# A change to a kernel

A Trainium2 kernel in Tile for eight cores. Each change is traced through the code before it is run; then its result is given, and at the end why.

## The inputs

From the reference program:

~~~python
D_MODEL = 1024
BATCH = 1
SEQ = 2048
DEPTH = 1
N_META = 16
D_MIX = D_MODEL
CONV_WIDTH = D_MIX // 4
HG_WIDTH = D_MIX // 2
HG_HEAD_DIM = 128
HG_HEADS = HG_WIDTH // HG_HEAD_DIM
POOL_WIDTH = D_MIX - CONV_WIDTH - HG_WIDTH
POOL_WINDOWS = (2, 4, 8, 16)
POOL_GROUPS = len(POOL_WINDOWS)
POOL_GROUP_DIM = POOL_WIDTH // POOL_GROUPS
SHORT_CONV_K = 3
FFN_CONV_K = 3
D_FF = 2816
CHUNK = 64
D_IN = 3 * CONV_WIDTH + 4 * HG_WIDTH + POOL_WIDTH
ALPHA = (2 * DEPTH) ** 0.25
BETA = (8 * DEPTH) ** -0.25
LN_EPS = 1e-5
RMS_EPS = 1e-6
F_FLOOR = 1e-30
SPLIT_SIZES = (CONV_WIDTH,) * 3 + (HG_WIDTH,) * 4 + (POOL_WIDTH,)
SPLIT_IDX = tuple(int(s) for s in np.cumsum(SPLIT_SIZES)[:-1])
kernel_name = "hymba_conv_hgrn2_pool_deepnorm"
_first_inputs = setup_float32
_narrow_inputs = setup_float32
~~~

The reference program's inputs, by name, type and shape, before any split over the cores:

~~~text
x: bfloat16 [1, 2048, 1024]
meta_tokens: bfloat16 [16, 1024]
hg_lower_bounds: bfloat16 [1, 512]
w_in: bfloat16 [1, 1024, 3072]
w_conv: bfloat16 [1, 256, 3]
w_pool: bfloat16 [1, 4, 64, 64]
pool_scale: bfloat16 [1, 256]
hg_norm_g: bfloat16 [1, 128]
w_o: bfloat16 [1, 1024, 1024]
ln1_g: bfloat16 [1, 1024]
ln1_b: bfloat16 [1, 1024]
w_up: bfloat16 [1, 1024, 5632]
w_ffn_conv: bfloat16 [1, 5632, 3]
b_ffn_conv: bfloat16 [1, 5632]
w_down: bfloat16 [1, 2816, 1024]
ln2_g: bfloat16 [1, 1024]
ln2_b: bfloat16 [1, 1024]
~~~

## The kernel

This version passes the check below. Parts that the changes do not touch are left out, as marked.

~~~python
import numpy as np
import ml_dtypes
import concourse.bass as bass
import concourse.tile as tile
from concourse import mybir
from concourse.libnrt import PhysicalAddress, get_dma_mask_from_physical, logical_to_physical_core_id
F32 = mybir.dt.float32
BF = mybir.dt.bfloat16
U8 = mybir.dt.uint8
ALU = mybir.AluOpType
ACTF = mybir.ActivationFunctionType
P = 128
HALO = 18
NT = 274
NY = 258
ALPHA = 2.0 ** 0.25
LN_EPS = 1e-5
RMS_EPS = 1e-6
F_FLOOR = 1e-30
WCOLS = 80
def input_shard_spec():
    return {}
def _core_table():
    t = np.zeros((8, P, WCOLS), np.float32)
    for c in range(8):
        for j in range(8):
            t[c, :, 16 + j] = 1.0 if j < c else 0.0
            t[c, :, 24 + j] = 0.0 if j < c else 1.0
        t[c, :64, 68] = 1.0 / 2
        t[c, 64:, 68] = 1.0 / 4
        t[c, :64, 69] = 1.0 / 8
        t[c, 64:, 69] = 1.0 / 15 if c == 0 else 1.0 / 16
        t[c, :64, 70] = 1.0 / 2
        t[c, 64:, 70] = 1.0 / 4
# ... lines 35 to 41 left out
def _masks():
    s = np.arange(P)[:, None]
    t = np.arange(P)[None, :]
    ms = [(s // 4 == t // 4) & (s <= t), (s // 16 == t // 16) & (s // 4 < t // 4), (s // 64 == t // 64) & (s // 16 < t // 16)]
    m = np.stack(ms, 1).astype(np.uint8)
    return np.repeat(m[:, :, None, :], 4, axis=2)
def _early_table():
    t = np.zeros((8, P, 34), np.float32)
    for c in range(8):
        if c:
            t[c, :HALO, :HALO] = np.eye(HALO)
            t[c, :, 18:34] = 8192.0
        else:
            t[c, HALO:HALO + 16, 2:18] = np.eye(16)
            t[c, :, 18:20] = 8192.0
    return t.astype(ml_dtypes.bfloat16)
def _rev(ap):
    dims = [list(d) for d in ap.ap]
    st, n = dims[-1]
    dims[-1] = [-st, n]
    return bass.AP(tensor=ap.tensor, offset=ap.offset + st * (n - 1), ap=dims)
def _address(logical, arm):
    return PhysicalAddress.from_phys(logical_to_physical_core_id(logical, arm.node_id_4), node_id=arm.node_id_4)
def _mask(src, dst, arm):
    return get_dma_mask_from_physical(logical_to_physical_core_id(src, arm.node_id_4), logical_to_physical_core_id(dst, arm.node_id_4))
def kernel(tc, ins, outs):
    nc = tc.nc
    out = outs[0]
    PSUM = bass.MemoryType.PSUM
    with (
        nc.allow_low_precision("bf16 compute"),
        tc.tile_pool(name="cst", bufs=1) as cst,
        tc.tile_pool(name="big", bufs=1) as big,
        tc.tile_pool(name="work", bufs=2) as work,
        tc.tile_pool(name="psum", bufs=8, space=PSUM) as psum,
    ):
        def ps(name):
            return psum.tile([P, 512], F32, tag="ps", name=name)
# ... lines 80 to 85 left out
        OFF_B, OFF_C, OFF_D = 49152, 98304, 114688
        x2 = ins["x"][0]
        ct = cst.tile([P, WCOLS], F32, name="ct")
        identt = cst.tile([P, P], BF, name="identt")
        onest = cst.tile([P, P], BF, name="onest")
        meant = cst.tile([P, P], BF, name="meant")
        aidentt = cst.tile([P, P], BF, name="aidentt")
        ident, ones, mean, aident = identt[:], onest[:], meant[:], aidentt[:]
        early = cst.tile([P, 34], BF, name="early")
        dg, hbig = early[0:HALO + 16, 0:18], early[:, 18:34]
        warm = cst.tile([P, P], BF, name="warm")
        nc.vector.memset(warm[:], 1.0)
        msk = cst.tile([P, 3, 512], U8, name="msk")
        xm = [big.tile([P, 1024], BF, offset=OFF_D + 2048 * i, name=f"xm{i}") for i in range(2)]
        xh = big.tile([HALO + 16, 1024], BF, offset=OFF_D + 4096, name="xh")
# ... lines 101 to 103 left out
        W = {}
        off = 0
        for nm, (c0, n) in cols.items():
            W[nm] = big.tile([P, 8, n], BF, offset=off, name=f"win_{nm}")
            off += 16 * n
        vecs = cst.tile([P, P], BF, name="vecs")
        fct = cst.tile([P, 384], BF, name="fct")
        nc.gpsimd.memset(vecs[:], 0.0)
        nc.gpsimd.memset(fct[:], 0.0)
        def load_w(nm, k0=0, k1=8, eng=nc.sync):
            c0, n = cols[nm]
            eng.dma_start(W[nm][:, k0:k1, :], w_in[:, k0:k1, c0:c0 + n])
        nc.gpsimd.dma_start(xh[HALO:HALO + 16, :], ins["meta_tokens"][:, :])
        nc.scalar.dma_start(identt[:], ident_d[:])
# ... lines 118 to 142 left out
        wpb = cst.tile([P, 2, P], BF, name="wpb")
# ... lines 144 to 149 left out
        nc.vector.memset(meant[:], 1.0 / 1024)
        nc.gpsimd.tensor_scalar(aident, ident, ALPHA, None, ALU.mult)
        zero = cst.tile([P, 1], F32, name="zero")
        nc.vector.memset(zero[:], 0.0)
        mhalf = cst.tile([P, 1], F32, name="mhalf")
        nc.vector.memset(mhalf[:], -0.5)
        epsr = cst.tile([P, 2], F32, name="epsr")
        nc.vector.memset(epsr[:, 0:1], RMS_EPS)
        nc.vector.memset(epsr[:, 1:2], LN_EPS)
        def region(start, end):
            at = [start]
            def alloc(name, shape, dtype):
                n = int(np.prod(shape[1:])) * mybir.dt.size(dtype)
                t = big.tile(shape, dtype, offset=at[0], name=name)
                at[0] += (n + 63) // 64 * 64
                assert at[0] <= end, (name, at[0] - end)
                return t
            return alloc
        E = mybir.EngineType
# ... lines 169 to 171 left out
        NB = 288
        fg = bt("fg", [P, 4, NB], F32)
        R = bt("R", [P, 4, 272], F32)
# ... lines 175 to 177 left out
        KB = [[dt(f"K{i}", [P, 4, NB], BF) for i in range(4)]]
# ... lines 179 to 206 left out
        def table_set(name, after):
            t = nc.scalar.preload_act_table_set(name)
            for a in after:
                tc.add_manual_dep(t.ins, a.ins.name, nosync, reason="table set follows the last user of the one before")
            return t
        def behind(inst, t):
            tc.add_manual_dep(inst.ins, t.ins.name, nosync, reason="uses the table set")
            return inst
        tw = ps("warm")
        def warmup(n):
            for _ in range(n):
                nc.tensor.matmul(tw[:].rearrange("p (a b) -> p a b", a=4), warm[:], warm[:].unsqueeze(1).to_broadcast([P, 4, P]), start=True, stop=True)
        xT = cst.tile([P, 8, NT], BF, name="xT")
        def xm_tr(T):
            c0 = HALO + T * P
            for k0, n in ((0, 2), (2, 2), (4, 4)):
                pt = psum.tile([P, n, P], BF, tag="ps", name="pt")
                for k in range(n):
                    nc.tensor.transpose(pt[:, k, :], xm[T][:, (k0 + k) * P:(k0 + k + 1) * P], ident)
                (nc.vector.tensor_copy if k0 < 4 else nc.scalar.copy)(xT[:, k0:k0 + n, c0:c0 + P], pt[:])
        nc.scalar.preload_act_table_set("sigmoid_and_others")
        with tc.manual_schedule(engines={E.PE}):
# ... lines 229 to 232 left out
            for k in range(8):
                nc.tensor.matmul(phv[:, k, :], xh[:, k * P:(k + 1) * P], dg, start=True, stop=True)
            nc.vector.tensor_copy(xT[:, :, 0:HALO], phv)
            xm_tr(1)
            warmup(1)
        A = [late("A0", [P, 4, NT], BF), late("A1", [P, 4, P + HALO], BF), late("A2", [P, 4, 32], BF)]
        for a in A:
            nc.gpsimd.memset(a[:], 0.0)
        def inproj(w, m, c0=0):
            t = ps("pin")
            for k in range(8):
                nc.tensor.matmul(t[:, c0:NT], W[w][:, k, m * P:(m + 1) * P], xT[:, k, c0:NT], start=(k == 0), stop=(k == 7))
            return t
# ... lines 246 to 248 left out
        for k0, k1 in ((0, 1), (1, 2), (2, 4), (4, 6), (6, 8)):
            for h in range(4):
                for k in range(k0, k1):
                    nc.tensor.matmul(tf[h][:, 0:NT], W["f"][:, k, h * P:(h + 1) * P], xT[:, k, :], start=(k == 0), stop=(k == 7))
                    if k == 0:
                        nc.tensor.matmul(tf[h][:, 0:16], ones, hbig, start=False, stop=False, skip_group_check=True)
        for h in range(4):
            sigs.append(nc.scalar.activation(fg[:, h, 0:NT], tf[h][:, 0:NT], ACTF.Sigmoid))
            sigs.append(nc.scalar.activation(K0[:, h, 0:NT], tf[h][:, 0:NT], ACTF.Sigmoid, scale=-1.0))
            nc.vector.tensor_scalar(fg[:, h, 0:NT], fg[:, h, 0:NT], F_FLOOR, None, ALU.max)
            nc.vector.tensor_tensor_scan(_rev(R[:, h, 0:271]), _rev(fg[:, h, 1:272]), zero[:].to_broadcast([P, 271]), 1.0, ALU.mult, ALU.add)
            nc.vector.tensor_mul(kd[:, h, 0:272], K0[:, h, 0:272], R[:, h, :])
# ... lines 261 to 271 left out
        def itok_mm(c):
            t = ps("pi")
            for k in range(8):
                nc.tensor.matmul(t[:], xT[:, k, 128 * c:128 * c + 128], W["i"][:, k, :], start=(k == 0), stop=(k == 7))
            nc.scalar.copy(itok[c][:], t[:])
        def kd_tr(c):
            t = psum.tile([P, 4, P], BF, tag="ps", name="ptk")
            for h in range(4):
                nc.tensor.transpose(t[:, h, :], kd[:, h, C0[c]:C0[c] + 128], ident)
            nc.scalar.copy(kdT[c][:], t[:])
# ... lines 282 to 284 left out
        ti = psum.tile([P, 4, P], BF, tag="ps", name="ti")
# ... lines 286 to 299 left out
        def ksteps(lev, u, nblk, dec):
            for j in (1, 2, 3):
                s = KB[lev][j - 1]
                d = KB[lev][j]
                if u < 16:
                    sv = s[:].rearrange("p h (n b) -> p (h n) b", b=4 * u)
                    dv = d[:].rearrange("p h (n b) -> p (h n) b", b=4 * u)
                    D_ = dec[:, :, j:j + 1].to_broadcast([P, nblk, j * u])
                    nc.vector.tensor_mul(dv[:, :, 0:j * u], sv[:, :, 0:j * u], D_)
                    nc.scalar.copy(dv[:, :, j * u:j * u + u], KB[lev][0][:].rearrange("p h (n b) -> p (h n) b", b=4 * u)[:, :, j * u:j * u + u])
                else:
                    sv = s[:, :, 0:256].rearrange("p h (n b) -> p h n b", b=4 * u)
                    dv = d[:, :, 0:256].rearrange("p h (n b) -> p h n b", b=4 * u)
                    D_ = dec[:, :, :, j:j + 1].to_broadcast([P, 4, 4, j * u])
                    nc.vector.tensor_mul(dv[:, :, :, 0:j * u], sv[:, :, :, 0:j * u], D_)
        def kcopy(lev, u, j):
            dv = KB[lev][j][:, :, 0:256].rearrange("p h (n b) -> p h n b", b=4 * u)
            sv = KB[lev][0][:, :, 0:256].rearrange("p h (n b) -> p h n b", b=4 * u)
            nc.gpsimd.tensor_copy(dv[:, :, :, j * u:j * u + u], sv[:, :, :, j * u:j * u + u])
# ... lines 319 to 332 left out
        def evac(lev, c, t, b, t0):
            n = 128 if c < 2 else 32
            r = slice(128 - n, 128)
            def v(x):
                x = x[:, :, 0:n]
                return x[:, :, t0:n] if b >= n else x.rearrange("p h (m b) -> p h m b", b=b)[:, :, :, t0:b]
            m = msk[r, lev, :].rearrange("p (h t) -> p h t", h=4)[:, :, 128 - n:128]
            t = t[r, 0:4 * n].rearrange("p (h t) -> p h t", h=4)
            nc.vector.copy_predicated(v(A[c][r]), v(m), v(t))
        vt = cst.tile([P, 4, 64], F32, name="vt")
        gs = late("gs", [P, 4, NY], BF)
        silus = []
        def gate(h):
            t = inproj("g", h, 16)
            silus.append(behind(nc.scalar.activation(gs[:, h, :], t[:, 16:NT], ACTF.Silu), t_silu))
        def block4(c):
            n, k0 = (128 if c < 2 else 32), C0[c]
            t0 = k0 + 128 - n
            t = ps("pA")
            for h in range(4):
                for j in range(4):
                    nc.tensor.matmul(t[:, h * n + j:(h + 1) * n:4], KB[0][j][:, h, k0:k0 + 128], Q[:, h, t0 + j:t0 + n:4], start=True, stop=True)
            evac(0, c, t, 128, 0)
        with tc.manual_schedule(engines={E.PE}):
# ... lines 357 to 369 left out
        def later(inst):
            tc.add_manual_dep(inst.ins, trig.ins.name, mybir.DependencyInfo(mybir.DependencyClass.Sync, mybir.DependencyReason.DATA), reason="weights queue behind the exchange")
        wo = big.tile([P, 8, 1024], BF, offset=OFF_C, name="wo")
        later(nc.sync.dma_start(wo[:], ins["w_o"][0].rearrange("(k p) n -> p k n", p=P)))
        w_up = ins["w_up"][0].rearrange("(k p) (g n) -> p k g n", p=P, g=2)
        WU = {}
        def load_up(c, o):
            WU[c] = big.tile([P, 8, 2, 256], BF, offset=o, name=f"wup{c}")
            for g in range(2):
                later(nc.sync.dma_start(WU[c][:, :, g, :], w_up[:, :, g, 256 * c:256 * c + 256]))
        for c in range(4):
            load_up(c, OFF_B + 8192 * c)
        l2g = cst.tile([P, 512], BF, name="l2g")
        l2b = cst.tile([P, 512], BF, name="l2b")
# ... lines 384 to 386 left out
        avg = cst.tile([P, 3, P], F32, name="avg")
        later(nc.sync.dma_start(avg[:], avg_d[:]))
        l2gq = cst.tile([P, 256], BF, name="l2gq")
        l2bq = cst.tile([P, 256], BF, name="l2bq")
# ... lines 391 to 393 left out
        with tc.manual_schedule(engines={E.PE}):
            block4(1)
            block4(2)
            pv_ = psum.tile([P, 4, P], BF, tag="ps", name="pv_")
# ... lines 398 to 404 left out
        def fcw(jj, tp):
            return vt[:, 1 + tp, jj:jj + 1]
        def wcv(m, tp):
            return vt[:, 1 + tp, 44 + m:45 + m]
# ... lines 409 to 413 left out
        yT = big.tile([P, 8, NY], BF, offset=0, name="yT")
        QC = dt("QC", [P, 4, HALO], BF)
        QF = dt("QF", [P, 4, 256], BF)
        QCF = dt("QCF", [P, 4, HALO], BF)
# ... lines 418 to 428 left out
        with tc.manual_schedule(engines={E.PE, E.DVE, E.Pool, E.Activation}):
            for c in range(3):
                n, k0 = (128 if c < 2 else 32), C0[c]
                t0 = k0 + 128 - n
                t = ps("pA")
                for h in range(4):
                    for j in (1, 2, 3):
                        o_ = t[:, h * n:(h + 1) * n].rearrange("p (m b) -> p m b", b=16)[:, :, 4 * j:4 * j + 4]
                        r_ = Q4[:, h, t0:t0 + n].rearrange("p (m b) -> p m b", b=16)[:, :, 4 * j:4 * j + 4]
                        nc.tensor.matmul(o_, KB[1][j - 1][:, h, k0:k0 + 128], r_, start=True, stop=True)
                evac(1, c, t, 16, 4)
            for j in (1, 2, 3):
# ... lines 441 to 470 left out
            nc.vector.tensor_mul(wgt[:], wgt[:], mk)
            def diag(eng, h, j):
                w_ = wgt[:, h, j:j + 1]
                if eng == 0:
                    nc.vector.tensor_scalar(dgm[:, min(h, 2), j, :], ident, w_, None, ALU.mult)
                elif eng == 1:
                    nc.scalar.mul(dgm[:, min(h, 2), j, :], ident, w_)
                else:
                    nc.gpsimd.tensor_scalar(dgm[:, min(h, 2), j, :], ident, w_, None, ALU.mult)
            pvs = []
            def pool_in(m):
                t = inproj("p", m)
                v = bt2(f"pv{m}", [P, NT], F32)
                nc.scalar.copy(v[:], t[:, 0:NT])
                pvs.append(v)
# ... lines 486 to 491 left out
            for h in range(4):
                nc.tensor.matmul(t[:, h * 32 + 16:h * 32 + 32], KB[2][0][:, h, 160:288], Q16[:, h, 272:288], start=True, stop=True)
            evac(2, 2, t, 128, 16)
            for c in range(2):
                c0 = 128 * c
                t = ps("pA")
                for h in range(4):
                    for j in (1, 2, 3):
                        o_ = t[:, h * 128:(h + 1) * 128].rearrange("p (m b) -> p m b", b=64)[:, :, 16 * j:16 * j + 16]
                        r_ = Q16[:, h, c0:c0 + 128].rearrange("p (m b) -> p m b", b=64)[:, :, 16 * j:16 * j + 16]
                        nc.tensor.matmul(o_, KB[2][j - 1][:, h, c0:c0 + 128], r_, start=True, stop=True)
                evac(2, c, t, 64, 16)
            t = ps("pAx")
            tv = t[:].rearrange("p (c h t) -> p c h t", c=2, h=4)
            for c in range(2):
                for h in range(4):
                    nc.tensor.matmul(tv[:, c, h, :], K64[:, h, 128 * c:128 * c + 128], Q64[:, h, 128 * c + 64:128 * c + 128], start=True, stop=True)
            tx = tv
            t = ps("pAB")
            tab = t[:].rearrange("p (h t) -> p h t", h=4)
            for h in range(4):
                nc.tensor.matmul(tab[:, h, :], K128[:, h, 0:128], Q128[:, h, 128:256], start=True, stop=True)
            t = ps("pAC")
            tv = t[:, 0:8 * HALO].rearrange("p (c h t) -> p c h t", c=2, h=4)
            for h in range(4):
                nc.tensor.matmul(tv[:, 0, h, :], K128[:, h, 0:128], QC[:, h, :], start=True, stop=True)
                nc.tensor.matmul(tv[:, 1, h, :], K128[:, h, 128:256], Q64[:, h, 256:NT], start=True, stop=True)
            pool_in(1)
            nc.scalar.copy(A[0][:, :, 128:256], tab)
            nc.scalar.copy(A[0][:, :, 256:NT], tv[:, 0])
            nc.scalar.copy(A[1][:, :, 128:146], tv[:, 1])
            for c in range(2):
                nc.scalar.copy(A[c][0:64, :, 64:128], tx[0:64, c])
            fins = []
            for m in range(2):
                v = pvs[m]
                s = work.tile([P, NT], F32, name="pl_s", tag="w", bufs=10)
                s2 = bt2("pl_s2", [P, NT], F32) if m == 0 else work.tile([P, NT], F32, name="pl_s2", tag="w", bufs=10)
                nc.gpsimd.tensor_add(s[:, 1:NT], v[:, 1:NT], v[:, 0:NT - 1])
                if m == 0:
                    nc.gpsimd.tensor_add(s2[64:128, 3:NT], s[64:128, 3:NT], s[64:128, 1:NT - 2])
                    nc.gpsimd.tensor_copy(s2[0:64, 3:NT], s[0:64, 3:NT])
                    fins.append(s2)
                else:
                    nc.gpsimd.tensor_add(s2[:, 3:NT], s[:, 3:NT], s[:, 1:NT - 2])
                    s8 = work.tile([P, NT], F32, name="pl_s8", tag="w", bufs=10)
                    nc.gpsimd.tensor_add(s8[:, 7:NT], s2[:, 7:NT], s2[:, 3:NT - 4])
                    s16 = bt2("pl_s16", [P, NT], F32)
                    nc.gpsimd.tensor_add(s16[64:128, 16:NT], s8[64:128, 16:NT], s8[64:128, 8:NT - 8])
                    nc.gpsimd.tensor_copy(s16[0:64, 16:NT], s8[0:64, 16:NT])
                    fins.append(s16)
            def conv_a(m):
                tcc = inproj("c", 2 + m, 14)
                cc_s = work.tile([P, NT], F32, name="cc_s", tag="w", bufs=10)
                nc.scalar.copy(cc_s[:, 14:NT], tcc[:, 14:NT])
                return cc_s
            def conv_b(m, cc_s):
                tcv = inproj("c", 4 + m, 14)
                pr = work.tile([P, NT], F32, name="pr", tag="w", bufs=10)
                nc.vector.tensor_mul(pr[:, 14:NT], cc_s[:, 14:NT], tcv[:, 14:NT])
                cv = work.tile([P, NY], F32, name="cv", tag="w", bufs=10)
                nc.scalar.mul(cv[:], pr[:, 16:NT], wcv(m, 2))
                return pr, cv
            def conv_c(m, tp, pr, cv):
                nc.vector.scalar_tensor_tensor(cv[:], pr[:, 14 + tp:NT - 2 + tp], wcv(m, tp), cv[:], ALU.mult, ALU.add)
            def conv_d(m, cv):
                tcb = inproj("c", m, 16)
                nc.vector.tensor_mul(yT[:, m, :], cv[:], tcb[:, 16:NT])
            cc0 = conv_a(0)
            cc1 = conv_a(1)
            for h, j in ((1, 5), (1, 6), (3, 4), (3, 5), (3, 6)):
                diag(1, h, j)
            pd = [work.tile([P, NY], BF, name="pl_d", tag="wb", bufs=5) for m in range(2)]
            def pool_d(m):
                fin, v, d = fins[m], pvs[m], pd[m]
                nc.vector.scalar_tensor_tensor(d[:], fin[:, 16:NT], ct[:, 70 + m:71 + m], v[:, 16:NT], ALU.mult, ALU.subtract)
            def pool_e(m):
                fin, v, d = fins[m], pvs[m], pd[m]
                nc.vector.scalar_tensor_tensor(d[:, 0:1], fin[:, 16:17], ct[:, 68 + m:69 + m], v[:, 16:17], ALU.mult, ALU.subtract)
            acc = bt2("acc", [P, P], F32)
            def acc_step(j):
                sj, wj = srecv[:, j, 256:384], wgt[:, 2, j:j + 1]
                if j == 0:
                    nc.vector.tensor_scalar(acc[:], sj, wj, None, ALU.mult)
                else:
                    nc.vector.scalar_tensor_tensor(acc[:] if j < 6 else Sin[:, 256:384], sj, wj, acc[:], ALU.mult, ALU.add)
            acc_step(0)
            pool_d(0)
            acc_step(1)
            pool_e(0)
            for j in (2, 3, 4):
                acc_step(j)
            x0 = conv_b(0, cc0)
            acc_step(5)
            x1_ = conv_b(1, cc1)
            acc_step(6)
            conv_c(0, 1, *x0)
            def pool_m(m):
                t2 = ps("ppool")
                nc.tensor.matmul(t2[:, 0:NY], wpb[:, m, :], pd[m][:], start=True, stop=True)
                nc.scalar.mul(yT[:, 6 + m, :], t2[:, 0:NY], psc[:, m:m + 1])
            for hs, follow in (((0, 1), lambda: (pool_m(0), pool_d(1))), ((3,), lambda: (pool_e(1), conv_c(0, 0, *x0), conv_c(1, 1, *x1_), conv_c(1, 0, *x1_)))):
                t = ps("pSin")
                h0 = min(hs)
                for h in hs:
                    for j in range(7):
                        nc.tensor.matmul(t[:, 128 * (h - h0):128 * (h - h0) + 128], dgm[:, min(h, 2), j, :], srecv[:, j, 128 * h:128 * h + 128], start=(j == 0), stop=(j == 6))
                nc.vector.tensor_copy(Sin[:, 128 * h0:128 * h0 + 128 * len(hs)], t[:, 0:128 * len(hs)])
                follow()
            to = [ps(f"po{h}") for h in range(4)]
            for h in range(4):
                t = to[h]
                hs = slice(128 * h, 128 * h + 128)
                nc.tensor.matmul(t[:, 16:NT], itok[0][:, hs], A[0][:, h, 16:NT], start=True, stop=False, skip_group_check=True)
                nc.tensor.matmul(t[:, 128:NT], itok[1][:, hs], A[1][:, h, :], start=False, stop=False, skip_group_check=True)
                nc.tensor.matmul(t[:, 256:NT], itok[2][:, hs], A[2][:, h, 0:HALO], start=False, stop=False, skip_group_check=True)
            for h in range(4):
                t = to[h]
                hs = slice(128 * h, 128 * h + 128)
                nc.tensor.matmul(t[:, 16:256], Sin[:, hs], QF[:, h, 16:256], start=False, stop=False, skip_group_check=True)
                nc.tensor.matmul(t[:, 256:NT], Sin[:, hs], QCF[:, h, :], start=False, stop=True, skip_group_check=True)
            pool_m(1)
        with tc.manual_schedule(engines={E.PE, E.DVE, E.Activation}):
            lnx = []
            og = [bt2(f"og{h}", [P, NY], F32) for h in range(4)]
            def rms_a(h):
                t = to[h]
                sq = work.tile([P, NY], BF, name="sq", tag="wb", bufs=5)
                nc.scalar.activation(sq[:], t[:, 16:NT], ACTF.Square)
                nc.vector.tensor_mul(og[h][:], t[:, 16:NT], gs[:, h, :])
                return sq
            def rms_b(hs, sqs):
                rl = [work.tile([P, NY], F32, name="rl", tag="w", bufs=10) for h in hs]
                for h, r in zip(hs, rl):
                    t2 = ps("pss")
                    nc.tensor.matmul(t2[:, 0:NY], ones, sqs[h][:], start=True, stop=True)
                    behind(nc.scalar.activation(r[:], t2[:, 0:NY], ACTF.Ln, bias=epsr[:, 0:1], scale=1.0 / 128), t_ln)
                for r in rl:
                    lnx.append(behind(nc.scalar.activation(r[:], r[:], ACTF.Exp, scale=-0.5), t_ln))
                return rl
            def rms_c(h, rl):
                nc.vector.scalar_tensor_tensor(yT[:, 2 + h, :], og[h][:], gno, rl[:], ALU.mult, ALU.mult)
            sqs = [rms_a(h) for h in range(4)]
            conv_d(0, x0[1])
            rls = rms_b((0, 1), sqs)
            conv_d(1, x1_[1])
            rls += rms_b((2, 3), sqs)
            for h in range(4):
                rms_c(h, rls[h])
        for c in (4, 5):
            load_up(c, OFF_B + 8192 * c)
        for c in range(6, 11):
            load_up(c, 8192 * (c - 5))
        HW = NY // 2
        ln = region(OFF_D + 8192, OFF_D + 45056)
        z = ln("z", [P, 8, NY], BF)
        zsq = ln("zsq", [P, 8, NY], BF)
        x1 = big.tile([P, 8, NY], BF, offset=OFF_D + 56320, name="x1")
        KO = (6, 7, 0, 1, 2, 3, 4, 5)
        GRP = ((0, 1, 2), (3, 4, 5), (6, 7))
        tmq = [None, None]
        def zsum(t, H, fs):
            n, f0, f1 = len(fs), fs[0], fs[-1] + 1
            cs = slice(H * HW, H * HW + HW)
            nc.vector.scalar_tensor_tensor(z[:, f0:f1, cs], xT[:, f0:f1, 16 + H * HW:16 + H * HW + HW], ALPHA,
                                           t[:, 0:HW * n].rearrange("p (f t) -> p f t", t=HW), ALU.mult, ALU.add)
            nc.scalar.activation(zsq[:, f0:f1, cs], z[:, f0:f1, cs], ACTF.Square)
        def mix_mm(t, H, i_, f, ks):
            for k in ks:
                nc.tensor.matmul(t[:, i_ * HW:i_ * HW + HW], wo[:, k, f * P:(f + 1) * P], yT[:, k, H * HW:H * HW + HW], start=(k == KO[0]), stop=(k == KO[7]))
        def stats(H, g):
            cs = slice(H * HW, H * HW + HW)
            if g == 0:
                t = ps("pst")
                tmq[H] = (t[:, 0:HW], t[:, 256:256 + HW])
            tm, tq = tmq[H]
            for f in GRP[g]:
                nc.tensor.matmul(tm, mean, z[:, f, cs], start=(f == 0), stop=(f == 7), skip_group_check=True)
                nc.tensor.matmul(tq, mean, zsq[:, f, cs], start=False, stop=(f == 7), skip_group_check=True)
        ZP = [[ln(f"zp{v}{i}", [P, HW], BF) for i in range(3)] for v in range(2)]
        MS = ln("ms", [P, HW], F32)
        def pair(v, i, eng):
            a = (z, zsq)[v]
            eng.tensor_add(ZP[v][i][:], a[:, 2 * i, 0:HW], a[:, 2 * i + 1, 0:HW])
        def stats0(i):
            if i == 0:
                t = ps("pst")
                tmq[0] = (t[:, 0:HW], t[:, 256:256 + HW])
            a, b = (ZP[0][i][:], ZP[1][i][:]) if i < 3 else (z[:, i + 3, 0:HW], zsq[:, i + 3, 0:HW])
            nc.tensor.matmul(tmq[0][0], mean, a, start=(i == 0), stop=(i == 4), skip_group_check=True)
            nc.tensor.matmul(tmq[0][1], mean, b, start=False, stop=(i == 4), skip_group_check=True)
        ND = [[ln(f"zn{H}{g}", [P, 2, HW], F32) for g in range(4)] for H in range(2)]
        RS = [ln(f"rs{H}", [P, HW], F32) for H in range(2)]
        M2 = [ln(f"m2{H}", [P, HW], F32) for H in range(2)]
        def rstd(H):
            tm, tq = tmq[H]
            rs, m2 = RS[H], M2[H]
            nc.scalar.activation(m2[:], tm, ACTF.Square)
            if H == 0:
                nc.scalar.copy(MS[:], tm)
            nc.vector.tensor_sub(rs[:], tq, m2[:])
            nc.vector.tensor_scalar(rs[:], rs[:], 0.0, None, ALU.max)
            behind(nc.scalar.activation(rs[:], rs[:], ACTF.Ln, bias=epsr[:, 1:2]), t_ln)
            lnx.append(behind(nc.scalar.activation(rs[:], rs[:], ACTF.Exp, scale=-0.5), t_ln))
        def center(H, g):
            nc.vector.tensor_sub(ND[H][g][:], z[:, 2 * g:2 * g + 2, H * HW:H * HW + HW], tmq[H][0].unsqueeze(1).to_broadcast([P, 2, HW]))
        def scale(H, g):
            zn, cs = ND[H][g], slice(H * HW, H * HW + HW)
            nc.vector.tensor_mul(zn[:], zn[:], RS[H][:].unsqueeze(1).to_broadcast([P, 2, HW]))
            f = 2 * g
            nc.scalar.activation(x1[:, f, cs], zn[:, 0, :], ACTF.Identity, bias=l1b[:, f:f + 1], scale=l1g[:, f:f + 1])
            nc.gpsimd.tensor_scalar(x1[:, f + 1, cs], zn[:, 1, :], l1g[:, f + 1:f + 2], l1b[:, f + 1:f + 2], ALU.mult, ALU.add)
        WD = [big.tile([P, 11, 1024], BF, offset=OFF_D + 22528 * i, name=f"wdn{i}") for i in range(2)]
        w_dn = ins["w_down"][0].rearrange("(j p) n -> p j n", p=P)
        act = big.tile([P, 22, 256], BF, offset=OFF_D + 45056, name="act")
        def up_mm(t, j, g, c0, n, ks=range(8)):
            wt = WU[j // 2]
            o = (j % 2) * P
            for k in ks:
                nc.tensor.matmul(t[:, c0:c0 + n], wt[:, k, g, o:o + P], x1[:, k, c0:c0 + n], start=(k == 0), stop=(k == 7))
        pre = {}
        NPRE = 3
        def up_pre(H, ks, banks):
            for b in banks:
                up_mm(pre[b], b[0], b[1], H * HW, HW, ks)
        with tc.manual_schedule(engines={E.PE, E.DVE, E.Activation, E.Pool}):
            tg = [ps("pmix") for f in range(6)]
            for ks in (KO[0:3], KO[3:6]):
                for f in range(6):
                    mix_mm(tg[f], 0, 0, f, ks)
            for f in range(6):
                mix_mm(tg[f], 0, 0, f, KO[6:8])
                zsum(tg[f], 0, (f,))
                if f in (1, 3):
                    pair(0, f // 2, nc.gpsimd)
                    pair(1, f // 2, nc.gpsimd)
            pair(0, 2, nc.vector)
            t = ps("pmix")
            for i_, f in enumerate(GRP[2]):
                mix_mm(t, 0, i_, f, KO)
            zsum(t, 0, GRP[2])
            pair(1, 2, nc.vector)
            t10 = ps("pmix")
            mix_mm(t10, 1, 0, 0, KO)
            stats0(0)
            stats0(1)
            mix_mm(t10, 1, 1, 1, KO[0:4])
            stats0(2)
            stats0(3)
            stats0(4)
            mix_mm(t10, 1, 1, 1, KO[4:8])
            mix_mm(t10, 1, 2, 2, KO)
            rstd(0)
            for g in (2, 3):
                nc.gpsimd.tensor_sub(ND[0][g][:], z[:, 2 * g:2 * g + 2, 0:HW], MS[:].unsqueeze(1).to_broadcast([P, 2, HW]))
            center(0, 0)
            zsum(t10, 1, GRP[0])
            center(0, 1)
            t11 = ps("pmix")
            for i_, f in enumerate(GRP[1]):
                mix_mm(t11, 1, i_, f, KO)
            t12 = ps("pmix")
            for i_, f in enumerate(GRP[2]):
                mix_mm(t12, 1, i_, f, KO)
            stats(1, 0)
            scale(0, 0)
            scale(0, 1)
            zsum(t11, 1, GRP[1])
            zsum(t12, 1, GRP[2])
            scale(0, 2)
            scale(0, 3)
            banks = [(j, g) for j in range(NPRE) for g in range(2)] + [(NPRE, 0)]
            for b in banks:
                pre[b] = ps("pup")
            up_pre(0, (0, 1, 2, 3), banks[0:3])
            stats(1, 1)
            stats(1, 2)
            rstd(1)
            up_pre(0, (0, 1, 2, 3), banks[3:5])
            up_pre(0, (4, 5), banks[0:5])
            up_pre(0, range(6), banks[5:])
            up_pre(0, (6, 7), banks)
            center(1, 0)
            center(1, 1)
            scale(1, 0)
            center(1, 2)
            scale(1, 1)
            center(1, 3)
            scale(1, 2)
            scale(1, 3)
            t_silu2 = table_set("silu_and_others", lnx)
            for k in (0, 2, 4, 6):
                up_pre(1, (k, k + 1), banks)
        PIECES = tuple((32 * q, 32) for q in range(8))
        NQ = len(PIECES)
        NX = NQ - 1
        SPLIT = (0, 14, 14, 14, 14, 14, 14, 12)
        obl = cst.tile([P, 256], BF, name="obl")
        xr, xc, off = [], [], 0
        for t0, n in PIECES[:NX]:
            xr.append(big.tile([P, 8 * n // P, P], BF, offset=off, name=f"xr{len(xr)}"))
            xc.append(big.tile([P, 8 * n // P, P // n, n], BF, offset=OFF_C + off, name=f"xc{len(xc)}"))
            off += 16 * n
        assert off <= 8192
        def tokens_first(q):
            t0, n = PIECES[q]
            nc.gpsimd.tensor_copy(xc[q][:], x1[:, :, 2 + t0:2 + t0 + n].rearrange("p (h f) t -> p f h t", h=P // n))
            nc.sync.dma_start_transpose(xr[q][:], xc[q][:].rearrange("p f h t -> p (f h t)"))
        for i in range(2):
            nc.sync.dma_start(WD[i][:], w_dn[:, 11 * i:11 * i + 11, :])
        silus2 = []
        def glu(j, u):
            sl = work.tile([P, 256], F32, name="sl", tag="w", bufs=10)
            silus2.append(behind(nc.scalar.activation(sl[:], u[0][:], ACTF.Silu), t_silu2))
            (nc.gpsimd if j < 20 else nc.vector).tensor_mul(act[:, j, :], sl[:], u[1][:])
        with tc.manual_schedule(engines={E.DVE, E.Activation}):
            before = None
            for j in range(22):
                tt = []
                for g in range(2):
                    if (j, g) in pre:
                        tt.append(pre[j, g])
                    else:
                        tt.append(ps("pup"))
                        up_mm(tt[g], j, g, 0, NY)
                u = []
                for g in range(2):
                    jj = 22 * g + j
                    a = work.tile([P, 256], F32, name=f"u{g}", tag="w", bufs=10)
                    nc.scalar.activation(a[:], tt[g][:, 2:NY], ACTF.Identity, bias=fcb[:, jj:jj + 1], scale=fcw(jj, 2))
                    nc.vector.scalar_tensor_tensor(a[:], tt[g][:, 1:NY - 1], fcw(jj, 1), a[:], ALU.mult, ALU.add)
                    nc.vector.scalar_tensor_tensor(a[:], tt[g][:, 0:256], fcw(jj, 0), a[:], ALU.mult, ALU.add)
                    u.append(a)
                if before:
                    glu(*before)
                if 3 <= j < 3 + NX:
                    tokens_first(j - 3)
                before = (j, u)
            glu(*before)
            rt = cst.tile([P, 2], F32, name="rt")
            nc.scalar.activation(rt[:, 0:1], epsr[:, 1:2], ACTF.Abs_reciprocal_sqrt)
        gat, off = [], OFF_B
        for q, (t0, n) in enumerate(PIECES):
            gat.append(big.tile([P, 8, 8 * n], BF, offset=off, name=f"gat{q}"))
            off += 128 * n
        mvs = [cst.tile([P, 11], F32, name=f"mv{q}") for q in range(NQ)]
        for mv in mvs:
            nc.gpsimd.memset(mv[:], 1.0)
            nc.gpsimd.memset(mv[:, 2:3], LN_EPS)
        def down(t, q, js):
            t0, n = PIECES[q]
            w = 8 * n
            ts = slice(t0, t0 + n)
            for j in js:
                for h in range(P // n):
                    nc.tensor.matmul(t[n * h:n * h + n, 0:w], act[:, j, ts], WD[j // 11][:, j % 11, w * h:w * h + w],
                                     start=(j == 0), stop=(j == 21), tile_position=(0, n * h))
                if j == 19 and q >= NX:
                    for f in range(w // P):
                        for h in range(P // n):
                            nc.tensor.matmul(t[n * h:n * h + n, f * P:(f + 1) * P], x1[:, h * w // P + f, 2 + t0:2 + t0 + n], aident,
                                             start=False, stop=False, tile_position=(0, n * h))
        def ln2_a(q, t):
            st = work.tile([P, 6], F32, name="st")
            nc.vector.bn_stats(st[:], t[:, 0:8 * PIECES[q][1]])
            mv = mvs[q]
            nc.vector.bn_aggr(mv[:, 0:2], st[:])
            m, c = P // PIECES[q][1] - 1, 72 if PIECES[q][1] == 64 else 73
            nc.vector.tensor_scalar(bass.AP(tensor=mv.tensor, offset=mv[:, 3:4].offset, ap=[list(mv[:, 3:4].ap[0]), [m + 2, 2], [1, m]]),
                                    ct[:, c:c + m].unsqueeze(1).to_broadcast([P, 2, m]), mv[:, 0:1], None, ALU.mult)
            return mv
        lst = cst.tile([P, 12], F32, name="lst")
        eps2 = cst.tile([P, 2], F32, name="eps2")
        nc.gpsimd.memset(eps2[:, 0:1], 0.0)
        nc.gpsimd.memset(eps2[:, 1:2], 2 * LN_EPS)
        def ln2_last(t):
            th = ps("ph2")
            for h in range(4):
                o = slice(32 * h, 32 * h + 32)
                nc.tensor.matmul(th[o, 0:2], avg[:, 1, o], eps2[:], start=True, stop=False, tile_position=(0, 32 * h))
            nc.vector.bn_stats(lst[:, 0:6], t[:, 0:256])
            nc.vector.tensor_tensor(lst[:, 7:11:3], lst[:, 1:5:3], lst[:, 1:5:3], ALU.mult)
            for i, (a, w) in enumerate(((2, 2), (5, 2), (1, 1), (4, 1))):
                for h in range(4):
                    o = slice(32 * h, 32 * h + 32)
                    src, c = (lst[:, a:a + 1], 1) if w == 2 else (lst[:, a:a + 7:6], 0)
                    nc.tensor.matmul(th[o, c:2], avg[:, w, o], src, start=False, stop=i == 3, tile_position=(0, 32 * h))
            r2 = work.tile([P, 20], F32, name="r2")
            nc.vector.tensor_scalar(r2[:, 17:18], th[:, 0:1], th[:, 0:1], th[:, 1:2], ALU.mult, ALU.subtract)
            nc.vector.tensor_scalar(r2[:, 18:19], r2[:, 17:18], -1.0, LN_EPS, ALU.mult, ALU.max)
            nc.scalar.activation(r2[:, 19:20], r2[:, 18:19], ACTF.Abs_reciprocal_sqrt)
            y = work.tile([P, 256], F32, name="y32")
            nc.vector.scalar_tensor_tensor(y[:], t[:, 0:256], th[:, 0:1], l2gq[:], ALU.subtract, ALU.mult)
            return y, r2
        def ln2_b(q, t, mv):
            n = PIECES[q][1]
            w = 8 * n
            th = ps("ph2")
            np_ = P // n
            for h in range(np_):
                o = slice(n * h, n * h + n)
                nc.tensor.matmul(th[o, 0:2 * np_ + 3], avg[:, 0, o], mv[:, 0:2 * np_ + 3], start=True, stop=True, tile_position=(0, n * h))
            r2 = work.tile([P, 20], F32, name="r2")
            nc.vector.tensor_copy(r2[:, 0:2 * np_ + 3], th[:, 0:2 * np_ + 3])
            nc.vector.scalar_tensor_tensor(r2[:, 11:12 + np_], r2[:, 1:np_ + 2], 1.0, r2[:, np_ + 2:2 * np_ + 3], ALU.mult, ALU.mult, accum_out=r2[:, 18:19])
            nc.gpsimd.tensor_tensor(r2[:, 19:20], r2[:, 18:19], mhalf[:], ALU.pow)
            y = work.tile([P, w], F32, name=f"y{n}")
            nc.vector.scalar_tensor_tensor(y[:], t[:, 0:w], r2[:, 0:1], (l2g if n == 64 else l2gq)[:], ALU.subtract, ALU.mult)
            return y, r2
        def ln2_c(q, y, r2):
            ob = gat[q][:, 0] if q < NQ - 1 else obl[:]
            if q < NQ - 2:
                nc.scalar.mul(y[:], y[:], r2[:, 19:20])
                nc.gpsimd.tensor_add(ob, y[:], (l2b if PIECES[q][1] == 64 else l2bq)[:])
                return ob
            nc.vector.scalar_tensor_tensor(ob, y[:], r2[:, 19:20], (l2b if PIECES[q][1] == 64 else l2bq)[:], ALU.mult, ALU.add)
            return ob
        with tc.collective(replica_groups=[list(range(8))], shared_outs=[g_[:] for g_ in gat], sems=NQ) as cc:
            def send(q, ob):
                for arm in tc.SwitchCoreId([E.Pool], n=256):
                    rank, first = arm.logical % 8, arm.logical - arm.logical % 8
                    if rank:
                        cc.remote_dma(gat[q][:, rank], ob, remote_sem=cc.sems[q], pid=_address(first, arm).pnc,
                                      routing_id=_address(first, arm).rid, dma_engine_mask=_mask(first + rank, first, arm))
                    elif q == 0:
                        cc.wait_entry_barrier(synchronizes=[])
                    elif q == NQ - 1:
                        nc.gpsimd.dma_start(rows(q)[:, :, 0], obl[:])
            def rows(q):
                t0, n = PIECES[q]
                return out[0].rearrange("(r t) (h f) -> h t r f", r=8, f=8 * n)[:, t0:t0 + n]
            def store(qs):
                for arm in tc.SwitchCoreId([E.Pool, E.SP, E.Activation] if NQ - 1 in qs else [E.Pool, E.SP], n=256):
                    first = arm.logical - arm.logical % 8
                    if arm.logical == first:
                        for q in qs:
                            n = PIECES[q][1]
                            r0 = 1 if q == NQ - 1 else 0
                            cc.wait_inc(cc.sems[q], sum(bin(_mask(first + r, first, arm)).count("1") for r in range(1, 8)), acquire=[gat[q][:]])
                            for h in range(P // n):
                                (nc.sync if q < NQ - 2 else (nc.sync, nc.scalar, nc.sync, nc.gpsimd if q == NQ - 1 else nc.scalar)[h]).dma_start(rows(q)[h][:, r0:8], gat[q][n * h:n * h + n, r0:8])
            with tc.manual_schedule(engines={E.PE, E.DVE}):
                prev = None
                for q in range(NQ):
                    t = ps('pd')
                    down(t, q, range(SPLIT[q]))
                    if prev:
# ... lines 939 to 943 left out
                    if q < NX:
                        w = 8 * PIECES[q][1]
                        tz = big.tile([P, w], F32, offset=OFF_C + 8192 + 2048 * (q % 2), name=f"tz{q}")
                        nc.vector.scalar_tensor_tensor(tz[:], xr[q][:].rearrange("p f t -> p (f t)"), ALPHA, t[:, 0:w], ALU.mult, ALU.add)
                        t = tz
                    prev = (t, ln2_a(q, t)) if q < NQ - 1 else None
                yr = ln2_last(t)
                send(NQ - 1, ln2_c(NQ - 1, *yr))
            store((NQ - 2, NQ - 1))
~~~

## The check

Each version is built for the chip and then run in the instruction-level simulator with its race detector on. The run must end, and the outputs must be finite and agree with the reference within bounds. A version can fail by a data race, a semaphore race, a deadlock, NaN or inf, wrong values, a read of memory that it has not written, or a refusal by the build. The simulator fills memory that was never written with NaN and refuses most reads of bytes that still belong to an earlier tile. Tile gives a tile its slot at its first write; tiles of one tag take their slots in the order in which the code first writes them, while other ready work may be reordered; a deadlock over slots is found when the kernel is built.

## Change 1, to the kernel above

~~~diff
--- before.py
+++ after.py
@@ -659,27 +659,23 @@
         def mix_mm(t, H, i_, f, ks):
             for k in ks:
                 nc.tensor.matmul(t[:, i_ * HW:i_ * HW + HW], wo[:, k, f * P:(f + 1) * P], yT[:, k, H * HW:H * HW + HW], start=(k == KO[0]), stop=(k == KO[7]))
-        def stats(H, g):
+        ZP = [[ln(f"zp{v}{i}", [P, HW], BF) for i in range(6)] for v in range(2)]
+        MS = ln("ms", [P, HW], F32)
+        PAIRS = ((0, 0), (0, 2), (0, 4), (1, 0), (1, 3), (1, 6))
+        def pair(v, i, eng):
+            a, (H, f) = (z, zsq)[v], PAIRS[i]
             cs = slice(H * HW, H * HW + HW)
-            if g == 0:
-                t = ps("pst")
-                tmq[H] = (t[:, 0:HW], t[:, 256:256 + HW])
-            tm, tq = tmq[H]
-            for f in GRP[g]:
-                nc.tensor.matmul(tm, mean, z[:, f, cs], start=(f == 0), stop=(f == 7), skip_group_check=True)
-                nc.tensor.matmul(tq, mean, zsq[:, f, cs], start=False, stop=(f == 7), skip_group_check=True)
-        ZP = [[ln(f"zp{v}{i}", [P, HW], BF) for i in range(3)] for v in range(2)]
-        MS = ln("ms", [P, HW], F32)
-        def pair(v, i, eng):
-            a = (z, zsq)[v]
-            eng.tensor_add(ZP[v][i][:], a[:, 2 * i, 0:HW], a[:, 2 * i + 1, 0:HW])
-        def stats0(i):
-            if i == 0:
-                t = ps("pst")
-                tmq[0] = (t[:, 0:HW], t[:, 256:256 + HW])
-            a, b = (ZP[0][i][:], ZP[1][i][:]) if i < 3 else (z[:, i + 3, 0:HW], zsq[:, i + 3, 0:HW])
-            nc.tensor.matmul(tmq[0][0], mean, a, start=(i == 0), stop=(i == 4), skip_group_check=True)
-            nc.tensor.matmul(tmq[0][1], mean, b, start=False, stop=(i == 4), skip_group_check=True)
+            eng.tensor_add(ZP[v][i][:], a[:, f, cs], a[:, f + 1, cs])
+        def stats(H, *terms):
+            cs = slice(H * HW, H * HW + HW)
+            for w, i in terms:
+                a, b = (ZP[0][i][:], ZP[1][i][:]) if w == "p" else (z[:, i, cs], zsq[:, i, cs])
+                first, last = tmq[H] is None, (w, i) == (("f", 7), ("p", 5))[H]
+                if first:
+                    t = ps("pst")
+                    tmq[H] = (t[:, 0:HW], t[:, 256:256 + HW])
+                nc.tensor.matmul(tmq[H][0], mean, a, start=first, stop=last, skip_group_check=True)
+                nc.tensor.matmul(tmq[H][1], mean, b, start=False, stop=last, skip_group_check=True)
         ND = [[ln(f"zn{H}{g}", [P, 2, HW], F32) for g in range(4)] for H in range(2)]
         RS = [ln(f"rs{H}", [P, HW], F32) for H in range(2)]
         M2 = [ln(f"m2{H}", [P, HW], F32) for H in range(2)]
@@ -733,12 +729,9 @@
             pair(1, 2, nc.vector)
             t10 = ps("pmix")
             mix_mm(t10, 1, 0, 0, KO)
-            stats0(0)
-            stats0(1)
+            stats(0, ("p", 0), ("p", 1))
             mix_mm(t10, 1, 1, 1, KO[0:4])
-            stats0(2)
-            stats0(3)
-            stats0(4)
+            stats(0, ("p", 2), ("f", 6), ("f", 7))
             mix_mm(t10, 1, 1, 1, KO[4:8])
             mix_mm(t10, 1, 2, 2, KO)
             rstd(0)
@@ -753,19 +746,24 @@
             t12 = ps("pmix")
             for i_, f in enumerate(GRP[2]):
                 mix_mm(t12, 1, i_, f, KO)
-            stats(1, 0)
+            pair(0, 3, nc.gpsimd)
             scale(0, 0)
             scale(0, 1)
+            pair(1, 3, nc.vector)
+            stats(1, ("p", 3), ("f", 2))
             zsum(t11, 1, GRP[1])
+            pair(0, 4, nc.gpsimd)
             zsum(t12, 1, GRP[2])
+            pair(1, 4, nc.gpsimd)
+            pair(0, 5, nc.vector)
             scale(0, 2)
+            pair(1, 5, nc.vector)
             scale(0, 3)
             banks = [(j, g) for j in range(NPRE) for g in range(2)] + [(NPRE, 0)]
             for b in banks:
                 pre[b] = ps("pup")
             up_pre(0, (0, 1, 2, 3), banks[0:3])
-            stats(1, 1)
-            stats(1, 2)
+            stats(1, ("p", 4), ("f", 5), ("p", 5))
             rstd(1)
             up_pre(0, (0, 1, 2, 3), banks[3:5])
             up_pre(0, (4, 5), banks[0:5])
~~~

### Trace

1. The diff, hunk by hunk.
   - Hunk 1 replaces `stats(H, g)`, the old `pair` and `stats0`. `ZP` grows from 2x3 to 2x6 bf16 tiles. `PAIRS` gives each index a half and a first feature block. The new `stats(H, *terms)` writes `tmq[H]` in a "pst" bank of tag "ps".
   - Hunk 2 turns the `stats0` calls into `stats(0, ...)` with terms p0, p1, p2, f6, f7.
   - Hunk 3 adds `pair(0|1, 3..5)` on Pool and DVE, and replaces `stats(1, 0..2)` by two calls with terms p3, f2 and then p4, f5, p5.

2. Space in `ln = region(OFF_D + 8192, OFF_D + 45056)`, which is 36864 bytes. `HW` is 129.
   - `z` and `zsq` are 8*258*2 = 4128, padded to 4160 each: 8320.
   - `ZP` is 12 tiles of 258 bytes, padded to 320: 3840 (it was 1920).
   - `MS` is 576, `ND` 8*1088 = 8704, `RS` 1152, `M2` 1152.
   - The sum is 23744, so the assert in `alloc` holds with 13120 to spare.

3. `MS`, `ND`, `RS` and `M2` move up by 1920 bytes and the used end goes from OFF_D+30016 to OFF_D+31936. Does that reach a live tile? `act` starts at OFF_D+45056 and `x1` at OFF_D+56320. `wo` ends at 98304+16384 = 114688 = OFF_D. The `WU` tiles end at 98304. `WD` covers the range but is first written by a DMA traced after this block, so it waits for these tiles' releases. The earlier `bt`, `dt` and `late` regions have their allocations partly left out. Their printed readers (`rms_a`, `rms_c`, the scan matmuls) are all traced before this block, so waiting for their release closes no loop. The names `zp00` to `zp15` are distinct.

4. Coverage of the sums. For H=0, `PAIRS[0:3]` gives blocks 0+1, 2+3, 4+5, and f6 and f7 complete the eight. For H=1, p3 = (1,0) gives 0+1, f2 gives 2, p4 = (1,3) gives 3+4, f5 gives 5, p5 = (1,6) gives 6+7. Every block appears once. The slice `cs` inside `pair` comes from the half in `PAIRS`, and the one inside `stats` from its argument; for the f terms that is the right half. The weights are `mean` = 1/1024 throughout, so the pair sums are not scaled twice. The bf16 rounding of pair sums enters an average over 1024 features, the same treatment half 0 already had.

5. Flags. In `first, last = tmq[H] is None, (w, i) == (("f", 7), ("p", 5))[H]` the subscript binds before the comparison. First trip for H=0: `tmq[0]` is None, so `first` is True, a bank is taken, the `tm` matmul starts and the `tq` matmul has start False. p1: `first` False. Last, f7: `last` True. For H=1: p3 first, then f2, p4, f5 neither, p5 last. Does `tq` read stale bits at its first write? The Trainium skill's PSUM page states that a first matmul clears the written bits of the whole 2 KiB bank over the quadrants it writes, and that a later matmul without the flag overwrites where the bit is clear. The `tm` matmul covers 128 partitions and columns 0..128; `tq` uses 256..384 of the same bank, so its first write overwrites and the rest add. Only one start occurs per bank.

6. Half 1's group is now open across `up_pre(0, (0, 1, 2, 3), banks[0:3])`, whose k=0 matmuls start groups. Can those clear the pst bits? They write "pup" tiles, and pst for H=1 stays live until `center(1, 3)` reads `tmq[1][0]`, so the banks differ and the clear stays in its own bank. That question is answered in favour of the code.

7. Slots of tag "ps", eight bufs. First writes run: six `tg`, `t`, `t10`, pst0, `t11`, `t12`, pst1, then seven pups. The new pst1 first write is p3's, still after `t12`'s first write and before the first pup's in PE order, so the sequence is unaltered. At the fullest point pst1 and seven pups make eight; pst0 must be gone after `center(0, 1)`, `t10`, `t11`, `t12` after their `zsum`. All of those are DVE (or ACT copy) instructions traced before the pups.

8. Can the fixed orders of PE, DVE, Activation and Pool form a cycle? The new order per engine is:
   - DVE: `center(0,0)`, zsum t10, `center(0,1)`, mul 0, mul 1, pair(1,3), zsum t11, zsum t12, pair(0,5), mul 2, pair(1,5), mul 3, then rstd(1)'s subtract.
   - Activation: Square t10, scale 0, scale 1, Square t11, Square t12, scale 2, scale 3, then rstd(1).
   - Pool: two `ND` subtracts, pair(0,3), scale 0, scale 1, pair(0,4), pair(1,4), scale 2, scale 3.
   - PE: t11, t12, p3, f2, three pups, p4, f5, p5, further pups.

9. The waits between them.
   - pair(1,3) needs zsq blocks 0 and 1 from Square t10, which waits only for zsum t10.
   - pair(0,3) needs z from zsum t10.
   - pair(0,4) needs z blocks 3 and 4 from zsum t11; pair(1,4) needs Square t11.
   - pair(0,5) needs zsum t12, one place earlier on DVE; pair(1,5) needs Square t12, which waits for scale 0 and 1 on Activation and those for mul 0 and 1 on DVE, earlier.
   - p3 and f2 wait for pair(0,3), pair(1,3), z and zsq block 2. zsum t11 and t12 wait for matmuls that PE issues before p3.
   - The three pups need x1 blocks 0..3 from scale 0 and 1. p4 and p5 need Pool and DVE instructions that wait on none of the later PE work.
   Each edge points to something traced earlier, so the trace order itself is a valid execution and no cycle exists.

10. Is each ordering real, not only queue position? pair(0,5) reads on DVE what zsum t12 has just written on DVE. The Trainium skill's VectorE page says that the pipeline drain does not make such a read safe, so a wait is needed. Tile tracks accesses of tiles and generates the semaphores; `z`, `zsq` and `ZP` are ordinary tiles and no critical section is around. The PE reads of `ZP` get theirs likewise. No hand-made semaphore is touched.

11. Legality. `pair` on Pool reads and writes SBUF only, so the no-PSUM rule for GpSimd is kept. Half 1's operands start at an odd element (129*H), a multiple of two bytes, which the skill's SBUF page allows for bf16. Inputs and outputs start at partition 0, so no pair has inputs from different quadrants. The bf16 adds lie within `nc.allow_low_precision`.

12. Old callers: every printed `stats0` and `stats(1, g)` call is replaced, and `rstd`, `center` still read `tmq[H]` after the last term (p5 or f7). `_core_table` and `ksteps` are untouched; the left-out lines decide none of this.

13. Weighing: no fault was met. The riskiest new access is PE's read of `ZP[1][5]`, filled by DVE from Activation's `zsq` behind scale work; `pair(1, 5, nc.vector)` stands before `stats(1, ("p", 4), ("f", 5), ("p", 5))` and closes it. The forecast is a pass, with a small remainder for the shifted addresses over unseen regions.

Verdict before the run: it passes the check (chance of passing: 88 in 100).

### Result

The version passed the check.

## Why change 1 passed

A near version read memory that it had not written, or went out of bounds:

~~~text
concourse.bass_interp.WorkerFailure: Worker process crashed during simulation: 2 (exit code 1), 3 (exit code 1), 5 (exit code 1), 6 (exit code 1), 7 (exit code 1), 8 (exit code 1)
Worker 2 raised RuntimeError: Attempt to read data for sbuf tensor zp03_1057 (id: 128) accessed memory that's potentially conflicting with
- K4_1_183 (line 163, id: 38)
(The other workers' errors are in this exception's `raised`, and on stderr.)
~~~

From that version to this one:

~~~diff
--- before.py
+++ after.py
@@ -747,9 +747,9 @@
             for i_, f in enumerate(GRP[2]):
                 mix_mm(t12, 1, i_, f, KO)
-            stats(1, ("p", 3), ("f", 2))
             pair(0, 3, nc.gpsimd)
             scale(0, 0)
             scale(0, 1)
             pair(1, 3, nc.vector)
+            stats(1, ("p", 3), ("f", 2))
             zsum(t11, 1, GRP[1])
             pair(0, 4, nc.gpsimd)
~~~

The easiest place to break was the first statistics term of half 1. `stats(1, ("p", 3), ("f", 2))` makes PE read `ZP[0][3]` and `ZP[1][3]`, which have no writer except `pair(0, 3, nc.gpsimd)` and `pair(1, 3, nc.vector)`. In this version both pairs stand above that call, so Tile sees write, then read, and orders PE behind Pool and DVE. Terms p4 and p5 are likewise preceded by both of their pairs.

The near version differs only in where that line stands: above `pair(0, 3, nc.gpsimd)`. A read traced before the only write has no producer to wait for. Its message names exactly that tile: a read of `zp03` conflicts with `K4_1`, an earlier tile in those bytes. `zp03` is v=0, i=3, so the reader is most likely the first matmul of p3. The checker's stated refusal of bytes that still belong to an earlier tile decides the case, with the code supplying the order.

The operand sets are also complete: blocks 0+1, 2, 3+4, 5, 6+7 for half 1, with one start per bank.

On a chip. No chip run of this version is shown, and a pass in the simulator leaves that open.

The trace in hindsight. The forecast was right. Step 9 decided it: p3 and f2 wait for `pair(0,3)` and `pair(1,3)`, and every edge points to something traced earlier. Step 6 has one false phrase: "Half 1's group is now open across" the three-bank `up_pre`. It was open there before too, since the old `stats(1, 0)` stood above that call and `stats(1, 1)` below it. Step 13 called `ZP[1][5]` the riskiest access; the near run shows that p3's reads depended on one line's place. The pass settles, for the simulator, step 3's doubt about the shifted addresses over left-out regions, and steps 7 and 8 on slots and cycles.

To carry over. When sums move to pair buffers filled by other engines, check for each term that both of its pair writes stand above the matmul call in the code; a read written above its only writer has no producer to wait for, and the simulator refuses it while the bytes still belong to an earlier tile.
